# Two-layer modulated mixer network with S5 scan and block-factored feed-forward

A Trainium2 kernel in Tile, and a series of changes to it. Each change is traced through the code, then its result is given.

Layer 0 mixes the sequence with an S5 scan, a channel transform and a gated unit, and layer 1 with pooling and a gated value path; each layer ends in a feed-forward pair built from 2x2 block products. Most matmuls split each operand into a high and a low float32r part and accumulate three products in PSUM. After the scan, most of SBUF is a pool `slab` with one slot per tag (`A0` to `A15`, `W0` to `W7`, `R0` to `R7`, `Y0`, `Y1`, `T`, `E`), which successive phases reuse under new tile names through `slot` and the rotating `Slots`. Most weights are split into tiles of the four-deep tags `wh` and `wl`, many of them from staging tiles of the four-deep tag `st`. Tile derives waits from the tiles' readers and writers, so a slot passes to its next tile only when all accesses of the earlier tile are done.

## The inputs

The reference program's inputs, by name, type and shape:

~~~text
x_prompt: float32 [1, 128, 1024]
x_sample: float32 [1, 1024, 1024]
state_l0_s5_re: float32 [1, 2, 48, 64]
state_l0_s5_im: float32 [1, 2, 48, 64]
c: float32 [1, 1024]
c_ctx: float32 [1024]
l0_w_mod: float32 [1024, 6144]
l0_b_mod: float32 [6144]
l0_g_mix_pre: float32 [1024]
l0_g_mix_post: float32 [1024]
l0_g_ff_pre: float32 [1024]
l0_g_ff_post: float32 [1024]
l0_w_ff1: float32 [1024, 4096]
l0_w_ff2: float32 [4096, 1024]
l0_w_in: float32 [1024, 1024]
l0_w_out: float32 [1024, 1024]
l0_s5_lambda_re: float32 [2, 48, 64]
l0_s5_lambda_im: float32 [2, 48, 64]
l0_s5_log_dt: float32 [2, 48]
l0_s5_b_re: float32 [2, 48, 64, 16]
l0_s5_b_im: float32 [2, 48, 64, 16]
l0_s5_c_re: float32 [2, 48, 16, 64]
l0_s5_c_im: float32 [2, 48, 16, 64]
l0_s5_d: float32 [768]
l0_s5_w_glu: float32 [768, 768]
l0_s5_b_glu: float32 [768]
l0_fnet_w: float32 [4, 64, 64]
l0_fnet_b: float32 [4, 64]
l1_w_mod: float32 [1024, 6144]
l1_b_mod: float32 [6144]
l1_g_mix_pre: float32 [1024]
l1_g_mix_post: float32 [1024]
l1_g_ff_pre: float32 [1024]
l1_g_ff_post: float32 [1024]
l1_w_ff1: float32 [1024, 4096]
l1_w_ff2: float32 [4096, 1024]
l1_w_in: float32 [1024, 1536]
l1_w_out: float32 [1024, 1024]
l1_pool_w: float32 [4, 128, 128]
l1_pool_scale: float32 [512]
l1_gmlp_ln_g: float32 [512]
l1_gmlp_ln_b: float32 [512]
l1_gmlp_ws: float32 [4, 128, 128]
l1_gmlp_bs: float32 [4, 128]
~~~

## The kernel

This version passes the check below. Parts that the changes do not touch are left out, as marked.

~~~python
import math
from contextlib import ExitStack
import numpy as np
import concourse.bass as bass
import concourse.tile as tile
from concourse import mybir
F32 = mybir.dt.float32
FR = mybir.dt.float32r
I32 = mybir.dt.int32
BF16 = mybir.dt.bfloat16
AF = mybir.ActivationFunctionType
ALU = mybir.AluOpType
PSUM = bass.MemoryType.PSUM
D = 1024
NT = 9
EPS = 1e-6
G = 384
MAGIC = 12582912.0
TWO_PI_LOW = 6.2831850
HB = 12
NQ = 48
SC = 146
UC = 147
YC = 145
EARLY = 10
JSEQ = "ffffmmfffffmmmmmmmm"
AHA = (3, 7)
TB = 3
RW = 152
# ... lines 30 to 32 left out
    def __init__(self, K, *names):
        self.K, self.names, self.n = K, names, 0
    def tile(self, shape, dtype, name=None, tag=None, bufs=None):
        self.n += 1
        return slot(self.K, self.names[(self.n - 1) % len(self.names)], shape, dtype, name)
def slot(K, n, shape, dtype=F32, name=None):
    return K.slab.tile(shape, dtype, name=name or n, tag=n)
class Acts:
    def __init__(self, K):
        self.K, self.t = K, {}
    def block(self, n):
        if n // 3 not in self.t:
            self.t[n // 3] = slot(self.K, f"A{n // 3}", [128, 3, G], FR, "act")
        return self.t[n // 3][:, n % 3]
    def group(self, g):
        return [[self.block(16 * g + 8 * p + kb) for kb in range(8)] for p in range(2)]
def stage_tile(K, name="st"):
    return K.wst.tile([128, 8 * YC], F32, name=name, tag="st")
SLAB = [f"A{n}" for n in range(16)] + [f"W{n}" for n in range(8)] + [f"R{n}" for n in range(8)] + ["Y0", "Y1", "T"]
def ap_of(t, off, dims):
    return bass.AP(tensor=t.tensor, offset=t.offset + off, ap=[list(t.ap[0])] + [list(d) for d in dims])
def load_unit(K, src, n=1024, tags=("wh", "wl")):
    nc = K.nc
    st = stage_tile(K)
    nc.sync.dma_start(st[:, :n], src)
    wh = K.whp.tile([128, 1024], FR, name="wh", tag=tags[0])
    wl = K.wlp.tile([128, 1024], FR, name="wl", tag=tags[1])
    nc.scalar.activation(wh[:, :n], st[:, :n], AF.Copy)
    nc.vector.tensor_tensor(wl[:, :n], st[:, :n], wh[:, :n].bitcast(F32), op=ALU.subtract)
    return wh, wl
def mm3(nc, ps, sh, sl, mh, ml, start, stop, shared=False):
    nc.tensor.matmul(ps, sh, mh, start=start, stop=False, skip_group_check=shared)
    nc.tensor.matmul(ps, sh, ml, start=False, stop=False, skip_group_check=shared)
    nc.tensor.matmul(ps, sl, mh, start=False, stop=stop, skip_group_check=shared)
def bank(K, name, tags=None):
    tags = tags or K.bank_tags
    tag, bufs = tags[K.turn % len(tags)]
    K.turn += 1
    return K.psum.tile([128, 512], F32, name=name, tag=tag, bufs=bufs)
def mod_chunk(K, layer, ch):
    nc = K.nc
    ps = K.psum.tile([128, 512], F32, name="pmod", tag=K.mod_tag, bufs=2)
    sts = []
    for h in range(4):
        pool, tag = K.mod_pools[K.mod_turn % len(K.mod_pools)]
        K.mod_turn += 1
        st = stage_tile(K, "mst") if tag == "st" else pool.tile([128, 1024], F32, name="mst", tag=tag)
# ... lines 80 to 93 left out
def mod_cols(K, layer, piece, post, plus, half, out):
    nc = K.nc
    mrow = mod_chunk(K, layer, 2 * piece + half)
    pc = K.psum.tile([128, 512], F32, name="pmc", tag=K.mod_tag, bufs=2)
    for b in range(4):
        nc.tensor.transpose(pc[:, 128 * b:128 * b + 128], mrow[:, 128 * b:128 * b + 128], K.ident)
    bias = K.vec[layer]["b_mod"][:, 8 * piece + 4 * half:8 * piece + 4 * half + 4]
    nc.vector.tensor_reduce(out, ap_of(pc, 0, [(128, 4), (1, 2), (32, 4)]), axis=mybir.AxisListType.X, op=ALU.add)
    nc.vector.tensor_tensor(out, out, bias[:, :, None].to_broadcast([128, 4, 2]), op=ALU.add)
    if post is not None:
        nc.vector.scalar_tensor_tensor(out, out, plus, post[:, 4 * half:4 * half + 4, None].to_broadcast([128, 4, 2]),
                                       op0=ALU.add, op1=ALU.mult)
def mod_gate(K, layer, piece, post, half, dst):
    nc = K.nc
    row = K.mod_row()
    g = row[:, 128:136].rearrange("p (k s) -> p k s", s=2)
    mod_cols(K, layer, piece, post, 0.0, half, g)
    pg = K.psum.tile([128, 512], F32, name="pmg", tag=K.mod_tag, bufs=2)
    nc.tensor.transpose(pg[:8, :128], row[:, 128:136], K.ident)
    nc.scalar.activation(row[:8, :128], pg[:8, :128], AF.Copy)
    nc.sync.dma_start(dst[:, 512 * half:512 * half + 512].rearrange("s (k n) -> k s n", n=128), row[:8, :128])
def mod_jobs(K, wanted):
    jobs = []
    for layer, name, piece, what in wanted:
        if name[0] == "g":
            out = K.tc.dram_tile([2, D], F32, name=f"gate{layer}_{piece}")
        else:
            out = K.const.tile([128, 8, 2], F32, name=f"mc{layer}_{piece}")
# ... lines 122 to 130 left out
def rms_scales(K, ys):
    nc, v = K.nc, K.nc.vector
    n = len(ys)
    t = K.small.tile([128, 6, 3], F32, name="rms", tag="rms", bufs=4)
    for i, y in enumerate(ys):
        junk = K.small.tile([128, D], BF16, name="junk", tag="junk", bufs=1)
        nc.scalar.activation(junk, y, AF.Square, accum_out=t[:, 0, i:i + 1])
    t = t[:, :, :n]
    v.tensor_scalar(t[:, 1], t[:, 0], 1.0 / D, EPS, op0=ALU.mult, op1=ALU.add)
    nc.scalar.activation(t[:, 2], t[:, 1], AF.Sqrt)
    v.reciprocal(t[:, 3], t[:, 2])
    v.tensor_tensor(t[:, 4], t[:, 3], t[:, 3], op=ALU.mult)
    v.tensor_tensor(t[:, 4], t[:, 4], t[:, 1], op=ALU.mult)
    v.tensor_scalar(t[:, 4], t[:, 4], -0.5, 1.5, op0=ALU.mult, op1=ALU.add)
    v.tensor_tensor(t[:, 5], t[:, 3], t[:, 4], op=ALU.mult)
    return [t[:, 5, i:i + 1] for i in range(n)]
def group_streams(g):
    return [(0, 384, 0)] if g < 2 else [(0, 256, 0), (256, 384, 1)]
def act_tiles(K, g):
    if K.actp is None:
        return K.made.group(g)
    ts = [K.actp.tile([128, 8, G], FR, name=n, tag=n) for n in ("ah", "al")]
    return [[t[:, kb] for kb in range(8)] for t in ts]
def transpose_group(K, g, xn, scale, shift, diag=None):
    nc = K.nc
    ah, al = act_tiles(K, g)
    for kb in range(8):
# ... lines 158 to 165 left out
        tmp = K.small.tile([128, G], F32, name="tmp", tag="tmp", bufs=TB)
        for lo, hi, s in group_streams(g):
            nc.scalar.activation(tmp[:, lo:hi], ps[:, lo:hi], AF.Identity, scale=scale[:, kb, s:s + 1],
                                 bias=shift[:, kb, s:s + 1])
        if kb % 8 in AHA:
            nc.scalar.activation(ah[kb], tmp, AF.Copy)
        else:
            nc.vector.tensor_copy(ah[kb], tmp)
        nc.vector.tensor_tensor(al[kb], tmp, ah[kb].bitcast(F32), op=ALU.subtract)
    return ah, al
def mm_cm(K, g, act, w, ps, kbs=range(8)):
    ah, al = act
    wh, wl = w
    for kb in kbs:
        s = slice(128 * kb, 128 * kb + 128)
        mm3(K.nc, ps[:, :G], wh[:, s], wl[:, s], ah[kb], al[kb], kb == 0, kb == 7)
def mm_tm(K, i, act, w, ps):
    ah, al = act
    c = slice(128 * i, 128 * i + 128)
    for kb in range(8):
        wh, wl = w[kb // 2]
        s = slice(512 * (kb % 2), 512 * (kb % 2) + 512)
        K.nc.tensor.matmul(ps, ah[kb][:, c], wh[:, s], start=kb == 0, stop=False)
        K.nc.tensor.matmul(ps, ah[kb][:, c], wl[:, s], start=False, stop=False)
        K.nc.tensor.matmul(ps, al[kb][:, c], wh[:, s], start=False, stop=kb == 7)
def build(tc, A):
    nc = tc.nc
    K = Ctx()
# ... lines 194 to 197 left out
    with ExitStack() as top:
        K.const = top.enter_context(tc.tile_pool(name="const", bufs=1))
        K.small = top.enter_context(tc.tile_pool(name="small", bufs=2))
        vec = K.const.tile([128, A["vec"].shape[1]], F32, name="vec")
        nc.sync.dma_start(vec, A["vec"])
        cst = K.const.tile([128, A["cst"].shape[1]], F32, name="cst")
# ... lines 204 to 209 left out
        for layer in range(2):
            d = {}
            for name, n in VEC[layer]:
                d[name] = vec[:, o:o + n]
                o += n
            K.vec.append(d)
        csil = K.const.tile([128, 8, 32], F32, name="csil")
        nc.gpsimd.memset(csil, 0.0)
        nc.scalar.activation(csil[:, :, 0:2], vec[:, 0:16].rearrange("p (k s) -> p k s", s=2), AF.Silu)
        K.csil = csil
        K.xs = tc.dram_tile([D, D], F32, name="xs")
        K.xpd = tc.dram_tile([128, D], F32, name="xpd")
        K.wst = top.enter_context(tc.tile_pool(name="wst", bufs=4, reuse_waits="tile"))
        K.whp = top.enter_context(tc.tile_pool(name="whp", bufs=4, reuse_waits="tile"))
        K.wlp = top.enter_context(tc.tile_pool(name="wlp", bufs=4, reuse_waits="tile"))
        K.mod = [{}, {}]
        gd, yd = layer0_scan(K)
        K.psum = top.enter_context(tc.tile_pool(name="psum", bufs=1, space=PSUM, reuse_waits="tile"))
        K.bank_tags, K.side_tags = [("s0", 1), ("s1", 1), ("s2", 1)], [("t", 2)]
        K.actp = None
        K.slab = top.enter_context(tc.tile_pool(name="slab", bufs=1, reuse_waits="tile"))
        for n in SLAB:
            slot(K, n, [128, 1152], F32, "spare")
        slot(K, "E", [128, D], F32, "spare")
        mix = glu(K, gd, yd)
        for layer in range(2):
# ... lines 236 to 240 left out
def layer0_scan(K):
    tc, nc, A = K.tc, K.nc, K.A
    v = nc.vector
    with ExitStack() as ph:
        K.bank_tags, K.side_tags = [("m", 2), ("y", 2)], [("e", 2)]
        modp = ph.enter_context(tc.tile_pool(name="modp", bufs=2))
        K.mod_row = lambda: modp.tile([128, 512], F32, name="mrow", tag="mrow")
        K.mod_tag = "m"
        K.mod_pools = [(K.whp, "wh"), (K.wlp, "wl")]
        prep = ph.enter_context(tc.tile_pool(name="prep", bufs=1))
# ... lines 251 to 253 left out
        fin = prep.tile([128, 2, NQ], F32, name="fin")
        with ExitStack() as pa:
            K.psum = pa.enter_context(tc.tile_pool(name="psum_z", bufs=1, space=PSUM, reuse_waits="tile"))
            act_a = pa.enter_context(tc.tile_pool(name="acta", bufs=2, side="right", reuse_waits="tile"))
            fz = ph.enter_context(tc.tile_pool(name="fz", bufs=1, reuse_waits="tile"))
            zbs = [fz.tile([128, 1152], F32, name=f"zb{b}") for b in range(2)]
            with tc.tile_pool(name="io", bufs=1, reuse_waits="tile") as io:
                with tc.tile_pool(name="preptmp", bufs=1, side="right") as tmp:
                    s5_params(K, prep, tmp)
                    xsv = A["x_sample"].rearrange("(c s) d -> s c d", s=8)
                    xsd = K.xs.rearrange("(c s) d -> s c d", s=8)
                    def xtile(t):
                        return io.tile([128, D], F32, name=f"x{t}", tag=f"x{t % 6}")
                    for t in range(3, 6):
                        io.tile([128, D], F32, name="spare", tag=f"x{t}")
                    diag = [io.tile([128, 128], F32, name=f"diag{t}") for t in range(6)]
                    io.tile([128, 600], F32, name="spare")
                    xn = [xtile(t) for t in range(3)]
                    diag += [modp.tile([128, 128], F32, name=f"diag{t}", tag=f"diag{t}", bufs=1) for t in range(6, 9)]
                    tab = io.tile([80, 512 + 9 * 128], F32, name="postab")
                    nc.sync.dma_start(tab, A["pos"])
                    def load(g):
                        for t in range(3 * g, 3 * g + 3):
                            if g:
                                xn.append(xtile(t))
                            nc.sync.dma_start(xn[t], xsv[7 - t] if t < 8 else A["xp_perm"])
                    def keep(ts):
                        for t in ts:
                            nc.sync.dma_start(xsd[7 - t], xn[t])
                    posr = tmp.tile([128, 512], F32, name="posr")
# ... lines 284 to 313 left out
                    def transposed(g):
                        t = slice(3 * g, 3 * g + 3)
                        acts.append(transpose_group(K, g, xn[t], K.mod[0]["sc1"], K.mod[0]["sh1"], diag[t]))
# ... lines 317 to 329 left out
                K.actp = pa.enter_context(tc.tile_pool(name="actb", bufs=1, side="right", reuse_waits="tile"))
                transposed(2)
            s5t = ph.enter_context(tc.tile_pool(name="s5t", bufs=1, reuse_waits="tile"))
            for n, w_ in (("ftmp1", 576), ("er", 1024), ("bs", 64), ("cs", 64), ("xsb", 128)):
                s5t.tile([128, w_], F32, name="spare", tag=n)
            s5t.tile([128, 256], F32, name="spare", tag="bd")
            S = K.S5
            S.xd = {}
            efs, spill = {}, {}
            def tables(hb, pool, keep):
                ef = pool.tile([128, 2176], F32, name="ef", tag="ef", bufs=2 if pool is s5t else 1)
                s5_tables(K, s5t, hb, ef)
                if keep:
                    efs[hb] = ef
                else:
                    spill[hb] = tc.dram_tile([128, 2176], F32, name=f"ef{hb}")
                    nc.sync.dma_start(spill[hb], ef)
            early = list(range(2, EARLY)) + [0, 1]
            with tc.tile_pool(name="zt", bufs=2, side="right", reuse_waits="tile") as ztp:
# ... lines 349 to 362 left out
                def z_part(b, g, ps):
                    if g == 0:
                        zts[b] = ztp.tile([128, 8 * YC], F32, name="zt", tag="zt")
# ... lines 366 to 386 left out
        K.psum = ph.enter_context(tc.tile_pool(name="psum_s", bufs=1, space=PSUM, reuse_waits="tile"))
        fn_scope = ph.enter_context(ExitStack())
        fp = fn_scope.enter_context(tc.tile_pool(name="fn", bufs=1, reuse_waits="tile"))
        with tc.tile_pool(name="s5", bufs=1, side="right", reuse_waits="tile") as s5:
# ... lines 391 to 397 left out
            def inputs(hb):
                W = s5_inputs_of(K, s5, hb, zd[hb // 2])
                if hb not in efs:
                    pool = order[(hb + 1) % 3]
                    if hb in spill:
                        efs[hb] = pool.tile([128, 2176], F32, name="ef", tag="ef", bufs=2 if pool is s5t else 1)
                        nc.sync.dma_start(efs[hb], spill[hb])
                    else:
                        tables(hb, pool, True)
                W.m = s5_toeplitz(K, s5, hb)
                W.et, W.f = ef_views(efs[hb])
                return W
            W = inputs(0)
            held = None
            for hb in range(HB):
                s = s5_scan(K, s5, hb, W, fin)
                now = (hb, W, s, gd[hb // 2])
                if hb + 1 < HB:
                    W = inputs(hb + 1)
# ... lines 417 to 424 left out
def fnet_jobs(K, fp, zbs, yd):
    nc, A = K.nc, K.A
    v = nc.vector
    cd = fp.tile([128, 256], F32, name="cd")
    nc.sync.dma_start(cd, A["dft_ch"])
    pt = fp.tile([128, 256], F32, name="pt")
# ... lines 431 to 433 left out
    sign = fp.tile([128, 2], F32, name="sign")
    for k in range(2):
        nc.scalar.activation(sign[:, k:k + 1], K.ident[:, 0:1], AF.Copy, scale=0.0, bias=(1.0 - 2.0 * k) / 256)
    def channels(i):
        ps = K.psum.tile([128, 512], F32, name="pab", tag="e", bufs=2)
        for b in range(2):
            nc.tensor.matmul(ps[:, 256 * b:256 * b + 256], zbs[b][:, 128 * i:128 * i + 128], cd,
                             start=b == 0, stop=True, skip_group_check=True)
        return ps
    def step(par, n):
        i = 2 * n + 1 - par
        if n == 0:
            for b in range(2):
                acc[b] = K.psum.tile([128, 512], F32, name=f"pacc{b}", tag="m", bufs=2)
        tab = K.whp.tile([128, 1024], FR, name="wh", tag="wh")
# ... lines 449 to 452 left out
        ah = fp.tile([128, 512], FR, name="fah", tag="fah", bufs=1)
        al = fp.tile([128, 512], FR, name="fal", tag="fal", bufs=1)
# ... lines 455 to 468 left out
        for b in range(2):
            raw = fp.tile([128, 512], F32, name="fraw", tag="fal", bufs=1)
            nc.scalar.activation(raw, acc[b], AF.Copy)
            if par == 0:
                even[b] = pm = fp.tile([128, 512], F32, name=f"fe{b}")
            else:
                pm = fp.tile([128, 512], F32, name="fo", tag="fah", bufs=1)
# ... lines 476 to 482 left out
            for h, (op, rop) in enumerate(((ALU.add, ALU.subtract), (ALU.subtract, ALU.add))):
                y = fp.tile([128, 512], F32, name="fy", tag="fy", bufs=1)
# ... lines 485 to 487 left out
    def prompt():
        ps = channels(8)
        ab = fp.tile([128, 512], F32, name="fab", tag="fal", bufs=1)
        nc.scalar.activation(ab, ps, AF.Copy)
        pp = K.psum.tile([128, 512], F32, name="ppr", tag="e", bufs=2)
# ... lines 493 to 497 left out
        yp = fp.tile([128, 2, 128], F32, name="fyp", tag="fy", bufs=1)
# ... lines 499 to 502 left out
def nat(gt, g):
    v = gt.rearrange("p (t c) -> p c t", c=YC)
    if g < 2:
        return [(0, v[:, 48 * g:48 * g + 48])]
    return [(0, v[:, 96:128]), (256, v[:, 129:145])]
def glu(K, gd, yd):
# ... lines 509 to 512 left out
    if True:
        where = Slots(K, *(f"R{n}" for n in range(8)), "Y0", "Y1", "T", "W7")
        gh, gl = [], []
        for g in range(3):
            for out, name in ((gh, "gh"), (gl, "gl")):
                parts = [where.tile([128, 3, G], FR, name) for _ in range(2)]
# ... lines 519 to 533 left out
        for b in range(2):
            yb = stage_tile(K, "gt")
            nc.sync.dma_start(yb[:, :1152], yd[b])
            for g in range(3):
# ... lines 538 to 540 left out
                tmp = K.small.tile([128, G], F32, name="tmp", tag="tmp", bufs=TB)
                ah, al = acts[g]
                nc.scalar.activation(ah[6 + b], ps[:, :G], AF.Identity, bias=bias)
                v.tensor_scalar(tmp, ps[:, :G], bias, None, op0=ALU.add)
                v.tensor_tensor(al[6 + b], tmp, ah[6 + b].bitcast(F32), op=ALU.subtract)
        for o in range(6):
            wh, wl = load_unit(K, A["w_glu"][o], 768)
            for g in range(3):
# ... lines 549 to 553 left out
                sig = misc[:, G * k:G * k + G]
                nc.scalar.activation(sig, ps[:, :G], AF.Sigmoid, bias=K.vec[0]["b_glu"][:, o:o + 1])
                gg = ggs[:, k]
                nc.gpsimd.tensor_tensor(gg, gh[g][o].bitcast(F32), gl[g][o].bitcast(F32), op=ALU.add)
                v.tensor_tensor(gg, gg, sig, op=ALU.mult)
                ah, al = acts[g]
                nc.scalar.activation(ah[o], gg, AF.Copy)
                v.tensor_tensor(al[o], gg, ah[o].bitcast(F32), op=ALU.subtract)
    return acts
def norm_load(K, layer, which, s, t):
    gate = K.mod[layer]["gt1" if which == 0 else "gt2"]
    K.nc.sync.dma_start(t, gate[s:s + 1, :].to_broadcast([128, D]))
    return t
def add_normed(K, layer, which, gt, tiles, ys):
    nc, A = K.nc, K.A
    v = nc.vector
    last = layer == 1 and which == 1
    rs = [r for y in ys for r in rms_scales(K, [y])] if last else rms_scales(K, ys)
    xts = []
    for t, y in zip(tiles, ys):
        xt = stage_tile(K, "xr")[:, :D]
        xts.append(xt)
        if t == 8:
            nc.sync.dma_start(xt, A["x_prompt"] if layer == 0 and which == 0 else K.xpd)
        else:
            nc.sync.dma_start(xt, K.xs[128 * t:128 * t + 128, :])
        v.tensor_tensor(y, y, gt[int(t == 8)], op=ALU.mult)
    for t, y, xt, r in zip(tiles, ys, xts, rs):
        if last:
            out = A["out_p"] if t == 8 else A["out_s"][128 * t:128 * t + 128, :]
# ... lines 584 to 587 left out
    if last:
        return
    for y, r in zip(ys, rms_scales(K, ys)):
        v.tensor_scalar(y, y, r, None, op0=ALU.mult)
XQ = {}
for _ks, _ns in (([(j, i, p) for i in (1, 2) for j in (0, 1) for p in "hl"], [f"A{n}" for n in range(8)]),
                 ([(0, 6, "h"), (0, 6, "l"), (1, 6, "h"), (0, 5, "h"), (0, 5, "l"), (0, 7, "h"), (0, 7, "l"), (0, 3, "h")],
                  [f"A{n}" for n in range(8, 16)]),
                 ([(0, 3, "l"), (0, 4, "h"), (0, 4, "l")], ["W0", "W1", "W2"]),
                 ([(1, 6, "l"), (1, 5, "h"), (1, 5, "l")], ["Y0", "Y1", "T"]),
                 ([(1, 7, "h"), (1, 7, "l"), (1, 3, "h"), (1, 3, "l")], ["R0", "R1", "R2", "R3"]),
                 ([(1, 4, "h"), (1, 4, "l")], ["R5", "R7"])):
    XQ.update(zip(_ks, _ns))
def raw_tile(K, t, y, raw, scale, shift):
    nc = K.nc
    v = nc.vector
    for kh in range(2):
        ps = bank(K, "ptr", K.side_tags)
        for k in range(4):
            nc.tensor.transpose(ps[:, 128 * k:128 * k + 128], y[:, 512 * kh + 128 * k:512 * kh + 128 * k + 128], K.ident)
        for k in range(4):
            kb = 4 * kh + k
            if t == 8:
                for j in range(2):
                    for b in range(2):
                        nc.scalar.activation(raw[j][2 * kh + b][:, k, 256:288],
                                             ps[:, 128 * k + 64 * j + 32 * b:128 * k + 64 * j + 32 * b + 32],
                                             AF.Identity, scale=scale[:, kb, 1:2], bias=shift[:, kb, 1:2])
                continue
            o = raw[t // 4][2 * kh + t % 4 // 2][:, k, 128 * (t % 2):128 * (t % 2) + 128]
            x = ps[:, 128 * k:128 * k + 128]
            if k % 2:
                v.tensor_scalar(o, x, scale[:, kb, 0:1], shift[:, kb, 0:1], op0=ALU.mult, op1=ALU.add)
            else:
                nc.scalar.activation(o, x, AF.Identity, scale=scale[:, kb, 0:1], bias=shift[:, kb, 0:1])
def factors(K, j, raw, xq):
    nc = K.nc
    v = nc.vector
    b11, b12, b21, b22 = raw
    def split(i, x):
        h, l = xq[j][i] = [slot(K, XQ[j, i, p], [128, 4, 288], FR, f"x{j}{i}{p}") for p in "hl"]
        if i == 1:
            nc.scalar.activation(h, x, AF.Copy, scale=-1.0)
            v.scalar_tensor_tensor(l, x, -1.0, h.bitcast(F32), op0=ALU.mult, op1=ALU.subtract)
        else:
            nc.scalar.activation(h, x, AF.Copy)
            v.tensor_tensor(l, x, h.bitcast(F32), op=ALU.subtract)
    split(1, b11)
    split(2, b21)
    v.tensor_tensor(b11, b11, b12, op=ALU.subtract)
    split(5, b11)
    v.tensor_tensor(b11, b11, b22, op=ALU.add)
    split(6, b11)
    v.tensor_tensor(b12, b12, b22, op=ALU.subtract)
    split(7, b12)
    split(3, b22)
    v.tensor_tensor(b21, b21, b11, op=ALU.subtract)
    split(4, b21)
def mixer_out(K, layer, acts):
    nc, A = K.nc, K.A
    raw = [[slot(K, f"R{4 * j + n}", [128, 4, 288], F32, "raw") for n in range(4)] for j in range(2)]
    yp = Slots(K, "Y0", "Y1", "E")
    m = K.mod[layer]
    w = [[load_unit(K, A[f"w_out{layer}"][0, n]) for n in range(4)], []]
    whp, wlp = K.whp, K.wlp
    K.whp = K.wlp = Slots(K, *(f"W{n}" for n in range(8)))
    for n in range(4):
        w[1].append(load_unit(K, A[f"w_out{layer}"][1, n]))
    K.whp, K.wlp = whp, wlp
    gt = norm_load(K, layer, 0, 0, slot(K, "T", [128, D], F32, "gt"))
    y = {}
    for t, h in [(t, h) for h in range(2) for t in range(3)] + [(t, h) for t in (3, 8, 4, 5, 6, 7) for h in range(2)]:
        if h == 0:
            y[t] = yp.tile([128, D], F32, "y")
# ... lines 662 to 664 left out
        if h == 1:
            g = norm_load(K, layer, 0, 1, stage_tile(K, "gt")[:, :D]) if t == 8 else gt
            add_normed(K, layer, 0, {int(t == 8): g}, [t], [y[t]])
            raw_tile(K, t, y[t], raw, m["sc2"], m["sh2"])
    xq = [{}, {}]
    for j in range(2):
        factors(K, j, raw[j], xq)
    return xq
def ff_up(K, layer, xq, jobs):
# ... lines 674 to 678 left out
    K.mod_row = lambda: hs.tile([128, 512], F32, "mrow")
# ... lines 680 to 682 left out
    def pair(p):
# ... lines 684 to 689 left out
        ps = {x: K.psum.tile([128, 2, 512], F32, name=f"pu{x}", tag=f"s{(k + p) % 3}", bufs=1)
# ... lines 691 to 694 left out
        def split(i, x):
            if half[0] is None:
                half[0] = [pl.tile([128, 1024], FR, name=n, tag=n) for pl, n in ((K.whp, "wh"), (K.wlp, "wl"))]
                w[i] = [t[:, :512] for t in half[0]]
            else:
                w[i] = [t[:, 512:] for t in half[0]]
                half[0] = None
            wh, wl = w[i]
            nc.scalar.activation(wh, x, AF.Copy)
            v.tensor_tensor(wl, x, wh.bitcast(F32), op=ALU.subtract)
# ... lines 705 to 722 left out
        def product(x, i, start, js):
            if i not in w:
                weights(i)
            wh, wl = w[i]
            for j in js:
                h, l = xq[j][i]
                for kb in range(4):
                    s = slice(128 * kb, 128 * kb + 128)
                    mm3(nc, ps[x][:, j, :288], wh[:, s], wl[:, s], h[:, kb], l[:, kb], start and kb == 0, kb == 3, True)
        c, q = divmod(p, 4)
        def store(i, x):
            nc.sync.dma_start(hd[c][q, :, i - 1, :], x)
        def store_prompt(n, half, h):
            nc.sync.dma_start(hp[c][:, 2 * q + n, :, half], h[:, :, 256:288])
        main = lambda h: h[:, :, 0:256]
        cs = {1: ca[:, 0], 2: ca[:, 1], 5: cb[:, :576].rearrange("p (j c) -> p j c", j=2)}
        hh = {}
        for ks in ((11, 22), (12, 21)):
            x = hp2.tile([128, 2, 2, 288], F32, "h")
# ... lines 742 to 745 left out
            def copied(x, k):
                nc.scalar.activation(cs[k][:, g], part(x), AF.Copy)
            def hidden(k, x, c):
                h = hh[k][:, g]
                v.tensor_tensor(h, part(x), cs[c][:, g], op=ALU.subtract)
                v.scalar_tensor_tensor(h, h, 0.0, h, op0=ALU.max, op1=ALU.mult)
# ... lines 752 to 781 left out
        rt = [hs.tile([128, 2, 512], F32, "hsum") for _ in range(2)]
        vw = lambda t: t.rearrange("p (j c) -> p j c", j=2)
        def rsum(i, a, b, op):
            r[i] = rt[i in (4, 7)][:, i in (6, 4)]
            v.tensor_tensor(vw(r[i]), a, b, op=op)
            store(i, r[i])
# ... lines 788 to 797 left out
ZQ = {2: 0, 4: 1, 3: 2, 5: 3}
ZC = {1: ((6, 1, 6, ALU.add),), 7: ((7, 6, 7, ALU.add), (6, 5, 6, ALU.subtract), (5, 7, 5, ALU.subtract)),
      4: ((4, 7, 4, ALU.add),), 3: ((3, 3, 6, ALU.add),), 2: ((2, 2, 1, ALU.subtract),)}
def ff_down(K, layer, hd, hp):
    tc, nc, A = K.tc, K.nc, K.A
    v = nc.vector
    zq = {(a, b, n): slot(K, f"W{4 * a + 2 * b + n}", [128, 2, 512], F32, "z") for a in range(2) for b in range(2)
          for n in range(2)}
    zr = [slot(K, f"R{n}", [128, 2, 512], F32, "zr") for n in range(6)]
    zpr = slot(K, "R6", [128, 2, 512], F32, "zpr")
    def zk(a, b, i):
        if i in ZQ:
            return zq[a, b, ZQ[i] // 2][:, ZQ[i] % 2]
        n = 3 * (2 * a + b) + (1, 6, 7).index(i)
        return zr[n // 2][:, n % 2]
    hq = Slots(K, *(f"A{n}" for n in range(6)))
    hraw = Slots(K, "A6", "A7", "A8")
    pp = Slots(K, "A9", "A10")
    up, up7 = Slots(K, "Y0", "Y1"), Slots(K, "T")
    w2p = Slots(K, *(f"A{n}" for n in range(11, 16)))
    loads = [0]
    def weight_tile():
        loads[0] += 1
        if loads[0] % 8 < 3:
            return stage_tile(K, "raw")[:, :1024].rearrange("p (q n) -> p q n", q=2)
        return w2p.tile([128, 2, 512], F32, "raw")
    turn = 0
    for c in range(4):
        nq = (2, 2 if c < 3 else 1)
        nb = 2 * sum(nq)
        hpt = stage_tile(K, "hpt")[:, :1024].rearrange("p (b n) -> p b n", b=8)
        nc.sync.dma_start(hpt[:, :nb], hp[c][:, :nb].rearrange("p b j h n -> p b (j h n)"))
        hph = pp.tile([128, 8, 128], FR, name="hph", tag="hph")
        hpl = pp.tile([128, 8, 128], FR, name="hpl", tag="hpl")
        nc.scalar.activation(hph[:, :nb], hpt[:, :nb], AF.Copy)
        v.tensor_tensor(hpl[:, :nb], hpt[:, :nb], hph[:, :nb].bitcast(F32), op=ALU.subtract)
        ppr = [K.psum.tile([128, 512], F32, name="ppr", tag="t", bufs=2) for _ in range(2)]
        us = [up.tile([128, 2, 512], F32, "u") for _ in range(2)]
        quads = {}
        def quad(s, o, k):
            if (s, o, k) not in quads:
                x = quads[s, o, k] = weight_tile()
                b = 8 * c + 4 * s + k
                nc.sync.dma_start(x[:, :nq[s]], A[f"w_ff2_{layer}"][b:b + 2 * nq[s] - 1:2, :, 512 * o:512 * o + 512]
                                  .rearrange("b p n -> p b n"))
            return quads[s, o, k][:, :nq[s]]
        for i in (5, 0, 6, 1, 7, 4, 3, 2):
            ps = []
            if i:
                for a in range(2):
                    ps.append(K.psum.tile([128, 2, 512], F32, name="pz", tag=f"s{turn % 3}", bufs=1))
                    turn += 1
            for s in range(2):
# ... lines 851 to 856 left out
                elif i == 7:
                    u = up7.tile([128, 2, 512], F32, "u")[:, :n]
# ... lines 859 to 861 left out
                wh = K.whp.tile([128, 1024], FR, name="wh", tag="wh").rearrange("p (q n) -> p q n", q=2)[:, :n]
                wl = K.wlp.tile([128, 1024], FR, name="wl", tag="wl").rearrange("p (q n) -> p q n", q=2)[:, :n]
                nc.scalar.activation(wh, w, AF.Copy)
                v.tensor_tensor(wl, w, wh.bitcast(F32), op=ALU.subtract)
                if plain:
                    o, k = plain
                    for q in range(n):
                        b = 4 * s + 2 * q + k
                        first = i in (1, 0) and s == 0 and q == 0
                        end = i in (2, 4) and s == 1 and q == n - 1
                        nc.tensor.matmul(ppr[o], hph[:, b], wh[:, q], start=first, stop=False, skip_group_check=True)
                        nc.tensor.matmul(ppr[o], hph[:, b], wl[:, q], start=False, stop=False, skip_group_check=True)
                        nc.tensor.matmul(ppr[o], hpl[:, b], wh[:, q], start=False, stop=end, skip_group_check=True)
                if not i:
                    continue
                x = hraw.tile([128, 2, 512], F32, name="hr", tag="hr", bufs=3)[:, :n]
                nc.sync.dma_start(x, hd[c][2 * s:2 * s + n, :, i - 1, :].rearrange("q p n -> p q n"))
                hh = hq.tile([128, 2, 512], FR, name="hh", tag="hh", bufs=3)[:, :n]
                hl = hq.tile([128, 2, 512], FR, name="hl", tag="hl", bufs=3)[:, :n]
                if i == 1:
                    nc.scalar.activation(hh, x, AF.Copy, scale=-1.0)
                    v.scalar_tensor_tensor(hl, x, -1.0, hh.bitcast(F32), op0=ALU.mult, op1=ALU.subtract)
                else:
                    nc.scalar.activation(hh, x, AF.Copy)
                    v.tensor_tensor(hl, x, hh.bitcast(F32), op=ALU.subtract)
                for tp in range(4):
                    t = slice(128 * tp, 128 * tp + 128)
                    o = ps[tp // 2][:, tp % 2]
                    for q in range(n):
                        nc.tensor.matmul(o, hh[:, q, t], wh[:, q], start=s == 0 and q == 0, stop=False)
                        nc.tensor.matmul(o, hh[:, q, t], wl[:, q], start=False, stop=False)
                        nc.tensor.matmul(o, hl[:, q, t], wh[:, q], start=False, stop=s == 1 and q == n - 1)
            for a in range(2 if i else 0):
                for b in range(2):
# ... lines 896 to 927 left out
    for tiles in ((2, 0, 1), (3, 4, 5), (8, 6, 7)) if layer == 0 else ((2,), (3,), (6,), (7,), (8,), (0,), (1,), (4,), (5,)):
        for t in tiles:
            a, half, b = t // 4, t % 4 // 2, t % 2
            po = K.psum.tile([128, 2, 512], F32, name="pz", tag=f"s{turn % 3}", bufs=1)
# ... lines 932 to 953 left out
def layer1_mixer(K, acts):
    tc, nc, A = K.tc, K.nc, K.A
    v = nc.vector
    V = K.vec[1]
# ... lines 958 to 962 left out
    if True:
# ... lines 964 to 975 left out
        for b in range(4):
            w = load_unit(K, A["w_in1"][b])
            zt = [zs.tile([128, 1040], F32, "zp"), misc[:, 608 + 144 * (b % 2):752 + 144 * (b % 2)]]
            for x, n in zip(zt, (1024, 128)):
                nc.gpsimd.memset(x[:, 0:8], 0.0)
                nc.gpsimd.memset(x[:, 8 + n:16 + n], 0.0)
            for g in range(3):
                ps = bank(K, "pzp")
# ... lines 984 to 989 left out
            for s, n in enumerate((1024, 128)):
                cur, m = zt[s], n + 16
                ws = ws2.tile([128, 1040], F32, "wsum") if s == 0 else misc2[:, b % 2]
# ... lines 993 to 1001 left out
                ends = misc[:, 576 + 16 * s:592 + 16 * s].rearrange("p (k x) -> p k x", k=2)
                for k, x in enumerate((0, n - h)):
                    v.tensor_tensor(ends[:, k, :h], s0[:, x:x + h], inv[:, b, 8 * k:8 * k + h], op=ALU.mult)
                    v.tensor_tensor(u0[:, x:x + h], ends[:, k, :h], u0[:, x:x + h], op=ALU.subtract)
            for g in range(3):
                ps = bank(K, "ppw", K.side_tags)
                for lo, hi, s in group_streams(g):
                    o = 8 if s else 8 + G * g + lo
                    nc.tensor.matmul(ps[:, lo:hi], pw[:, b], zt[s][:, o:o + hi - lo], start=lo == 0, stop=True,
                                     skip_group_check=True)
                nc.scalar.activation(mx[g][b], ps[:, :G], AF.Copy, scale=V["pool_scale"][:, b:b + 1])
    if True:
        m0, m1 = (slot(K, n, [128, 1152], F32, "misc") for n in ("R7", "R6"))
        bc = [m0[:, 0:512], m0[:, 512:1024], m1[:, 0:512]]
        for k in range(3):
            nc.sync.dma_start(bc[k], A["gm_rows"][:, k].to_broadcast([128, 512]))
        ws = m1[:, 512:1024].rearrange("p (h q) -> p h q", h=4)
        nc.sync.dma_start(ws, A["gm_ws"])
        w = [load_unit(K, A["w_in1v"][n]) for n in range(4)]
        out = []
        def values(g):
            vts = []
            mm = (m0, m1)[g % 2]
            mv = mm[:, 1024:1048].rearrange("p (k x) -> p k x", x=2)
            vt2 = [slot(K, n, [128, 2, 4, 128], F32, "vt") for n in (("W6", "R0"), ("W7", "R1"))[g % 2]]
            for i in range(3):
                ps = bank(K, "pvv")
                mm_tm(K, i, acts[g], w, ps)
                vt = vt2[i // 2][:, i % 2]
                nc.scalar.activation(vt.rearrange("p h d -> p (h d)"), ps, AF.Gelu_apprx_tanh)
                st = mm[:, 1096:1120].rearrange("p (h x) -> p h x", x=6)
                for h in range(4):
                    v.bn_stats(st[:, h], vt[:, h])
                    v.bn_aggr(mv[:, 4 * i + h], st[:, h])
                vts.append(vt)
            rs = mm[:, 1048:1096].rearrange("p (k x) -> p k x", x=12)
            v.tensor_scalar(rs[:, 0], mv[:, :, 1], EPS, None, op0=ALU.add)
            nc.scalar.activation(rs[:, 1], rs[:, 0], AF.Sqrt)
            v.reciprocal(rs[:, 1], rs[:, 1])
            v.tensor_tensor(rs[:, 2], rs[:, 1], rs[:, 1], op=ALU.mult)
            v.tensor_tensor(rs[:, 2], rs[:, 2], rs[:, 0], op=ALU.mult)
            v.tensor_scalar(rs[:, 2], rs[:, 2], -0.5, 1.5, op0=ALU.mult, op1=ALU.add)
            v.tensor_tensor(rs[:, 3], rs[:, 1], rs[:, 2], op=ALU.mult)
            return vts, mv, rs
        svt = Slots(K, "T")
        def gated(g, vts, mv, rs):
            tmps = svt.tile([128, 2, 4, 128], F32, "svt")
            for i in range(3):
                vt = vts[i]
                c = slice(128 * i, 128 * i + 128)
                for h in range(4):
                    k = 4 * i + h
                    v.tensor_scalar(vt[:, h], vt[:, h], mv[:, k, 0:1], rs[:, 3, k:k + 1], op0=ALU.subtract, op1=ALU.mult)
                v2 = vt.rearrange("p h d -> p (h d)")
                v.tensor_tensor(v2, v2, bc[0], op=ALU.mult)
                v.tensor_tensor(v2, v2, bc[1], op=ALU.add)
                sv = bank(K, "psv", K.side_tags)
                for h in range(4):
                    nc.tensor.matmul(sv[:, 128 * h:128 * h + 128], vt[:, h], ws[:, h], start=h == 0, stop=True,
                                     skip_group_check=True)
                tmp = tmps[:, i % 2]
                v.tensor_tensor(tmp.rearrange("p h q -> p (h q)"), sv, bc[2], op=ALU.add)
                for k in range(2):
                    o = mp[g][2 + k][:, :, c]
                    v.tensor_tensor(o, o, tmp[:, 2 * k:2 * k + 2], op=ALU.mult)
            ah, al = made.group(g)
            for kb in range(8):
                nc.scalar.activation(ah[kb], mx[g][kb], AF.Copy)
                v.tensor_tensor(al[kb], mx[g][kb], ah[kb].bitcast(F32), op=ALU.subtract)
            out.append((ah, al))
        held = values(0)
        for g in range(3):
            nxt = values(g + 1) if g < 2 else None
            gated(g, *held)
            held = nxt
    return out
def exp_parts(K, pool, x, n):
    nc = K.nc
    T = lambda name, dt=F32: pool.tile([128, n], dt, name=name, tag=name)
# ... lines 1081 to 1096 left out
def s5_params(K, prep, tmp):
    nc, A = K.nc, K.A
    S = K.S5 = Ctx()
    S.col = prep.tile([128, 5, NQ], F32, name="s5col")
    nc.sync.dma_start(S.col, A["s5_col"])
    S.ntab = tmp.tile([128, 2, 34], F32, name="ntab")
    nc.sync.dma_start(S.ntab, A["s5_n"])
def s5_inputs(K, prep, tmp):
    nc, A, S = K.nc, K.A, K.S5
    S.b_in = tmp.tile([128, 2, NQ, 16], F32, name="s5b")
    nc.sync.dma_start(S.b_in, A["s5_b"])
    S.c = prep.tile([128, 2, NQ, 16], F32, name="s5c")
    nc.sync.dma_start(S.c, A["s5_c"])
    S.d = prep.tile([64, HB], F32, name="s5d")
    K.last_load = nc.sync.dma_start(S.d, A["s5_d"])
def s5_prep(K, prep, tmp):
# ... lines 1113 to 1116 left out
    S.bb = bb = prep.tile([128, 2, NQ, 16], F32, name="s5bb")
    fe = prep.tile([128, 2, NQ, 10], F32, name="s5fe")
    rr = prep.tile([128, 2, NQ, 24], F32, name="s5rr")
    S.fe, S.rr = fe, rr
    S.rho = prep.tile([128, NQ], F32, name="s5rho")
    T = lambda name, n=NQ: tmp.tile([128, n], F32, name=name, tag=name)
# ... lines 1123 to 1149 left out
    for dst, n0, n, q in ((fe, 0, 10, 0), (fe, 0, 10, 24), (rr, 10, 24, 0), (rr, 10, 24, 24)):
        ta = tmp.tile([128, 24, n], F32, name="ta", tag="ta")
        tb = tmp.tile([128, 24, n], F32, name="tb", tag="tb")
# ... lines 1153 to 1158 left out
        tr = tmp.tile([128, 24, n], F32, name="tr", tag="tr")
# ... lines 1160 to 1171 left out
    mp = tmp.tile([128, NQ, 9], F32, name="mp")
# ... lines 1173 to 1201 left out
    with K.tc.issue_after(K.last_diag.ins):
        bt = tmp.tile([128, NQ, 16], F32, name="bt")
# ... lines 1204 to 1208 left out
    S.fd = prep.tile([128, NQ, 10], F32, name="s5fd")
    v.tensor_tensor(S.fd, fe[:, 1], fe[:, 0], op=ALU.subtract)
    v.tensor_tensor(fe[:, 1], fe[:, 0], fe[:, 1], op=ALU.add)
def s5_tables(K, pool, hb, ef):
# ... lines 1213 to 1216 left out
    def T(shape, name, bufs=1):
        return pool.tile(shape, F32, name=name, tag=name, bufs=bufs)
# ... lines 1219 to 1233 left out
    for ri in range(2):
        ps = K.psum.tile([128, 512], F32, name="pet", tag="e", bufs=2)
# ... lines 1236 to 1250 left out
    px = K.psum.tile([128, 512], F32, name="px", tag="e", bufs=2)
# ... lines 1252 to 1268 left out
def ef_views(ef):
    return (ef[:, 0:1024].rearrange("p (r q x) -> p r q x", r=2, q=4),
            ef[:, 1024:2176].rearrange("p (r q x) -> p r q x", r=2, q=4))
def s5_inputs_of(K, pool, hb, zd):
# ... lines 1273 to 1276 left out
    W = Ctx()
    def T(shape, name, bufs):
        return pool.tile(shape, F32, name=name, tag=name, bufs=bufs)
# ... lines 1280 to 1304 left out
def s5_toeplitz(K, pool, hb):
    nc = K.nc
    xd = K.S5.xd[hb]
    m = pool.tile([128, 4, 128], F32, name="m", tag="m", bufs=3)
    for g in range(4):
        src = bass.AP(tensor=xd.tensor, offset=xd.offset + g * 16 * 240, ap=[[16, 8], [240, 16], [1, 128]])
        nc.sync.dma_start(m[:, g, :], src)
    return m
def s5_scan(K, pool, hb, W, fin):
# ... lines 1314 to 1317 left out
    def T(shape, name, bufs=1):
        return pool.tile(shape, F32, name=name, tag=name, bufs=bufs)
    vx = T([128, 2, 4, SC], "xp", 3)
    for d in range(2):
        pv = K.psum.tile([128, 2, 512], F32, name="pv", tag="v", bufs=1)
# ... lines 1323 to 1336 left out
    def rotated(x):
        for k in range(2):
            v.tensor_tensor(t[:, k], R[:, k:k + 1].to_broadcast([128, 2, 4, SC]), x, op=ALU.mult)
# ... lines 1340 to 1353 left out
def s5_out(K, pool, hb, W, s, gd):
# ... lines 1355 to 1357 left out
    yg = pool.tile([128, 4, YC], F32, name="yg", tag="yg", bufs=2)
    py = [K.psum.tile([128, 512], F32, name=f"py{par}", tag="y", bufs=2) for par in range(2)]
# ... lines 1360 to 1378 left out
VEC = (
# ... lines 1380 to 1382 left out
def cols(a):
    a = np.asarray(a)
    return np.ascontiguousarray(a.reshape(-1, 128).T)
def units_cm(w):
    w = np.asarray(w)
    k, n = w.shape
    return np.ascontiguousarray(w.reshape(k // 128, 128, n // 128, 128).transpose(2, 1, 0, 3)).reshape(n // 128, 128, k)
def bits12(x):
    m, e = np.frexp(x)
    return np.ldexp(np.round(m * 4096.0) / 4096.0, e).astype(np.float32)
# ... lines 1393 to 1418 left out
    def emb(n):
        ang = np.arange(n, dtype=np.float32)[:, None] * omega[None]
        ang = ang.astype(np.float64)
        return np.concatenate([np.sin(ang), np.cos(ang)], 1).astype(np.float32)
# ... lines 1423 to 1431 left out
    def q_cols(x):
        return np.asarray(x).reshape(2, HB, 2, 2, 64, -1).transpose(3, 4, 1, 0, 2, 5).reshape(128, NQ, -1)
# ... lines 1434 to 1469 left out
    def units_tm(w):
        w = np.asarray(w)
        n = w.shape[1] // 512
        return np.ascontiguousarray(w.reshape(4, 2, 128, n, 512).transpose(3, 0, 2, 1, 4)).reshape(n, 4, 128, 1024)
# ... lines 1474 to 1491 left out
_OUTS = {"out_p": (128, 1024), "out_s": (1024, 1024), "out_state": (128, 2, NQ)}
def kernel(**inputs):
# ... lines 1494 to 1499 left out
    for name, x in arrays.items():
        feed[f"in_{name}_dram"] = x
        aps[name] = nc.dram_tensor(f"in_{name}_dram", x.shape, mybir.dt.from_np(x.dtype), kind="ExternalInput").ap()
    for name, shape in _OUTS.items():
        aps[name] = nc.dram_tensor(f"{name}_dram", shape, F32, kind="ExternalOutput").ap()
# ... lines 1505 to 1512 left out
~~~

## The check

Each version is built for the chip and then run in the instruction-level simulator with its race detector on. The run must end, and the outputs must be finite and agree with the reference within bounds. A version can fail by a data race (a PSUM bank conflict among them), a semaphore race, a deadlock, NaN or inf, wrong values, a read of memory that it has not written, or a refusal by the build. The simulator fills memory that was never written with NaN and refuses most reads of bytes that still belong to an earlier tile. Tile gives a tile its slot at its first write; tiles of one tag take their slots in the order in which the code first writes them, while other ready work may be reordered; a deadlock over slots is found when the kernel is built.

## Change 1, to the kernel above

~~~diff
--- before.py
+++ after.py
@@ -855,7 +855,7 @@
                 elif i in (6, 3):
                     v.tensor_tensor(u, u, quad(s, 0, int(i == 3)), op=ALU.add)
                 elif i == 7:
-                    u = up7.tile([128, 2, 512], F32, "u")[:, :n]
+                    u = up.tile([128, 2, 512], F32, "u")[:, :n]
                     v.tensor_tensor(u, quad(s, 0, 0), quad(s, 1, 0), op=ALU.add)
                 plain = {1: (0, 0), 2: (0, 1), 0: (1, 0), 4: (1, 1)}.get(i)
                 w = quad(s, *plain) if plain else u
~~~

The `i == 7` weight sum in `ff_down` now takes its tile from `up`, which rotates over `Y0` and `Y1`, instead of from `up7` on `T`. Two things are to be checked: whether the `us` tiles have had their last read when the `i == 7` tiles take slots from `up`, and whether the next `c` draws its `us` pair from slots whose `i == 7` readers come earlier in the code.

At `c == 0` the fresh `up` has made no draw, so the two `us` tiles take `Y0` and `Y1`, and `slab` has `bufs=1`. The loop runs `i` through 5, 0, 6, 1, 7, 4, 3, 2. Draws three and four, at `i == 7`, fall on `Y0` for `s == 0` and `Y1` for `s == 1`. The branch `elif i in (6, 3)` adds into `u` in place, so the sums carried in the `us` pair are read again at `i == 3`, after 7. The pair has not had its last read.

The circle is this. The `i == 7`, `s == 0` sum waits for `Y0`. `Y0` is freed only after `us[0]` is read at `i == 3`, where `plain` is `None`, `w` is `u`, and `nc.scalar.activation(wh, w, AF.Copy)` reads it into a tile of tag `wh`. Tiles of that tag are first written in code order, and the `i == 7` one comes earlier. It is filled from the very `u` that waits for `Y0`.

Four draws per `c` over two names do restart each pair on `Y0`, after the `i == 7` conversions in the code. That place is sound but never reached: the build cannot place the first `i == 7` tile.

Verdict: it deadlocks.

Result: the version deadlocked.

~~~text
DeadlockException: Deadlock detected!
Tile raw_10320 (needed by I-10321, InstDMACopy from kernel.py::841) is waiting for a slot of tag 'st' of pool 'wst' (bufs=4); all of that tag's slots are held by hpt_10308, raw_10180, raw_9708, raw_9710.
Tile raw_10359 (needed by I-10360, InstDMACopy from kernel.py::841) is waiting for a slot of tag 'A11' of pool 'slab' (bufs=1); all of that tag's slots are held by raw_9747.
Tile raw_10361 (needed by I-10362, InstDMACopy from kernel.py::841) is waiting for a slot of tag 'A12' of pool 'slab' (bufs=1); all of that tag's slots are held by raw_9749.
Tile raw_10424 (needed by I-10425, InstDMACopy from kernel.py::841) is waiting for a slot of tag 'A13' of pool 'slab' (bufs=1); all of that tag's slots are held by raw_9812.
[cut]
~~~

## Change 2, to the kernel above

~~~diff
--- before.py
+++ after.py
@@ -813,7 +813,7 @@
     hq = Slots(K, *(f"A{n}" for n in range(6)))
     hraw = Slots(K, "A6", "A7", "A8")
     pp = Slots(K, "A9", "A10")
-    up, up7 = Slots(K, "Y0", "Y1"), Slots(K, "T")
+    up = Slots(K, "Y0", "Y1", "T")
     w2p = Slots(K, *(f"A{n}" for n in range(11, 16)))
     loads = [0]
     def weight_tile():
@@ -855,7 +855,7 @@
                 elif i in (6, 3):
                     v.tensor_tensor(u, u, quad(s, 0, int(i == 3)), op=ALU.add)
                 elif i == 7:
-                    u = up7.tile([128, 2, 512], F32, "u")[:, :n]
+                    u = up.tile([128, 2, 512], F32, "u")[:, :n]
                     v.tensor_tensor(u, quad(s, 0, 0), quad(s, 1, 0), op=ALU.add)
                 plain = {1: (0, 0), 2: (0, 1), 0: (1, 0), 4: (1, 1)}.get(i)
                 w = quad(s, *plain) if plain else u
~~~

The two `Slots` objects `up` and `up7` in `ff_down` become one, `up`, rotating over `Y0`, `Y1` and `T`, and the `i == 7` sum draws from it. Two things are to be checked: whether each `i == 7` tile, for both values of `s`, lands on a slot whose earlier tile has no read left, and whether the rotation's starting point at each `c` keeps the `us` pair intact until its last use.

Each `c` makes four draws from three names. At `c == 0` the `us` pair takes `Y0` and `Y1`, the `i == 7` tile for `s == 0` takes `T`, and the one for `s == 1` wraps to `Y0`. `T` collides with neither sum. `Y0` holds `us[0]`, and the branch `elif i in (6, 3)` updates `u` in place at `i == 3`, which follows 7 in the order 5, 0, 6, 1, 7, 4, 3, 2. So `us[0]` still has reads to come.

With one slot per tag, the `s == 1` sum waits for `us[0]` to be released. That needs its `i == 3` conversion, where `w` is `u` and `nc.scalar.activation(wh, w, AF.Copy)` first writes a `wh` tile. Tag `wh` is first written in code order, so the `wh` tile of `i == 7`, `s == 1` must come before, and its source is the tile still waiting for `Y0`. The circle is closed.

The starting point moves by 4 mod 3 = 1: at `c == 1` the pair is `Y1`, `T` and the `i == 7` tiles are `Y0`, `Y1`, so `s == 1` meets `us[0]` again. The build already stops in `c == 0`.

Verdict: it deadlocks.

Result: the version deadlocked.

~~~text
DeadlockException: Deadlock detected!
Tile raw_10359 (needed by I-10360, InstDMACopy from kernel.py::841) is waiting for a slot of tag 'A11' of pool 'slab' (bufs=1); all of that tag's slots are held by raw_9747.
Tile raw_10361 (needed by I-10362, InstDMACopy from kernel.py::841) is waiting for a slot of tag 'A12' of pool 'slab' (bufs=1); all of that tag's slots are held by raw_9749.
Tile raw_10461 (needed by I-10462, InstDMACopy from kernel.py::841) is waiting for a slot of tag 'A14' of pool 'slab' (bufs=1); all of that tag's slots are held by raw_9849.
Tile raw_10755 (needed by I-10756, InstDMACopy from kernel.py::841) is waiting for a slot of tag 'A15' of pool 'slab' (bufs=1); all of that tag's slots are held by raw_10143.
[cut]
~~~

## Change 3, to the kernel above

~~~diff
--- before.py
+++ after.py
@@ -1018,12 +1018,12 @@
         ws = m1[:, 512:1024].rearrange("p (h q) -> p h q", h=4)
         nc.sync.dma_start(ws, A["gm_ws"])
         w = [load_unit(K, A["w_in1v"][n]) for n in range(4)]
-        out = []
+        out = [None] * 3
         def values(g):
             vts = []
-            mm = (m0, m1)[g % 2]
+            mm = (m0, m1)[g // 2]
             mv = mm[:, 1024:1048].rearrange("p (k x) -> p k x", x=2)
-            vt2 = [slot(K, n, [128, 2, 4, 128], F32, "vt") for n in (("W6", "R0"), ("W7", "R1"))[g % 2]]
+            vt2 = [slot(K, n, [128, 2, 4, 128], F32, "vt") for n in (("W6", "R0"), ("W7", "R1"))[g // 2]]
             for i in range(3):
                 ps = bank(K, "pvv")
                 mm_tm(K, i, acts[g], w, ps)
@@ -1068,10 +1068,10 @@
             for kb in range(8):
                 nc.scalar.activation(ah[kb], mx[g][kb], AF.Copy)
                 v.tensor_tensor(al[kb], mx[g][kb], ah[kb].bitcast(F32), op=ALU.subtract)
-            out.append((ah, al))
+            out[g] = ah, al
         held = values(0)
-        for g in range(3):
-            nxt = values(g + 1) if g < 2 else None
+        for g in (0, 2, 1):
+            nxt = values({0: 2, 2: 1}[g]) if g != 1 else None
             gated(g, *held)
             held = nxt
     return out
~~~

The value and gating steps of `layer1_mixer` now run over the groups in the order 0, 2, 1, with buffers picked by `g // 2` and `out` filled by index. Two things are to be checked: whether `m0`, `W6` and `R0` are done with group 0 when `values(1)` writes them, and whether every read of `acts` precedes, in code order, the first write of a `made` tile in its slot.

The calls run `values(0)`, `values(2)`, `gated(0)`, `values(1)`, `gated(2)`, `gated(1)`. `g // 2` gives groups 0 and 1 `m0`, `W6`, `R0`, and group 2 `m1`, `W7`, `R1`. `gated(0)` makes the last reads of its `vt`, `mv` and `rs` ahead of `values(1)` in the code, so the new `vt` tiles and the rewrite of columns 1024:1120 of `m0` wait on those reads. The constants stay in columns 0:1024. Group 2's buffers are untouched by `values(1)`.

`Acts.block` puts block `n` on `A{n // 3}`: group 0 spans `A0` to `A5`, group 1 `A5` to `A10`, group 2 `A10` to `A15`. On `A10`, `values(1)` reads blocks 30 and 31 before `gated(2)` writes 32. On `A5` the code order is reversed: `gated(0)` writes block 15, `al[7]`, before `values(1)` reads 16 and 17.

That write waits for the older `A5` tile. The remaining readers are the `mm_tm` matmuls of `values(1)`, which need `w`, `acts[1]` and three banks that the Gelu reads of `values(2)` free. None needs block 15, so they go ahead and no circle forms. `out[g]` keeps group order.

Verdict: it passes the check.

Result: the version passed the check.

## Change 4, to the kernel above

~~~diff
--- before.py
+++ after.py
@@ -589,34 +589,28 @@
         return
     for y, r in zip(ys, rms_scales(K, ys)):
         v.tensor_scalar(y, y, r, None, op0=ALU.mult)
+PLACE = {t: (n // 4, n % 4 // 2, n % 2) for n, t in enumerate((0, 1, 2, 6, 7, 3, 4, 5))}
 XQ = {}
-for _ks, _ns in (([(j, i, p) for i in (1, 2) for j in (0, 1) for p in "hl"], [f"A{n}" for n in range(8)]),
-                 ([(0, 6, "h"), (0, 6, "l"), (1, 6, "h"), (0, 5, "h"), (0, 5, "l"), (0, 7, "h"), (0, 7, "l"), (0, 3, "h")],
-                  [f"A{n}" for n in range(8, 16)]),
-                 ([(0, 3, "l"), (0, 4, "h"), (0, 4, "l")], ["W0", "W1", "W2"]),
-                 ([(1, 6, "l"), (1, 5, "h"), (1, 5, "l")], ["Y0", "Y1", "T"]),
-                 ([(1, 7, "h"), (1, 7, "l"), (1, 3, "h"), (1, 3, "l")], ["R0", "R1", "R2", "R3"]),
-                 ([(1, 4, "h"), (1, 4, "l")], ["R5", "R7"])):
-    XQ.update(zip(_ks, _ns))
-def raw_tile(K, t, y, raw, scale, shift):
+for _j, _ns in ((0, "A0 A1 A2 A3 A4 A11 A12 A13 A14 A15 R1 R0 R3 W0"),
+                (1, "A5 A6 A7 A8 A9 A10 W1 W2 Y0 Y1 T R2 R5 R7")):
+    XQ.update(zip([(_j, i, p) for i in (1, 2, 5, 6, 7, 3, 4) for p in "hl"], _ns.split()))
+def raw_tile(K, t, y, raw, scale, shift, both=False):
     nc = K.nc
     v = nc.vector
+    tmp = stage_tile(K, "praw")[:, :1024].rearrange("p (k n) -> p k n", k=8) if t == 8 else None
     for kh in range(2):
         ps = bank(K, "ptr", K.side_tags)
         for k in range(4):
             nc.tensor.transpose(ps[:, 128 * k:128 * k + 128], y[:, 512 * kh + 128 * k:512 * kh + 128 * k + 128], K.ident)
         for k in range(4):
             kb = 4 * kh + k
+            x = ps[:, 128 * k:128 * k + 128]
             if t == 8:
-                for j in range(2):
-                    for b in range(2):
-                        nc.scalar.activation(raw[j][2 * kh + b][:, k, 256:288],
-                                             ps[:, 128 * k + 64 * j + 32 * b:128 * k + 64 * j + 32 * b + 32],
-                                             AF.Identity, scale=scale[:, kb, 1:2], bias=shift[:, kb, 1:2])
+                nc.scalar.activation(tmp[:, kb], x, AF.Identity, scale=scale[:, kb, 1:2], bias=shift[:, kb, 1:2])
                 continue
-            o = raw[t // 4][2 * kh + t % 4 // 2][:, k, 128 * (t % 2):128 * (t % 2) + 128]
-            x = ps[:, 128 * k:128 * k + 128]
-            if k % 2:
+            j, half, b = PLACE[t]
+            o = raw[j][2 * kh + half][:, k, 128 * b:128 * b + 128]
+            if both and k % 2:
                 v.tensor_scalar(o, x, scale[:, kb, 0:1], shift[:, kb, 0:1], op0=ALU.mult, op1=ALU.add)
             else:
                 nc.scalar.activation(o, x, AF.Identity, scale=scale[:, kb, 0:1], bias=shift[:, kb, 0:1])
~~~

`XQ` is rebuilt with a new slot order, `raw_tile` places sample tiles through `PLACE`, and tile 8 goes to a staging tile `tmp` instead of `raw`. Two things are to be checked: whether columns 256:288 of every `raw` block are written before `factors` reads them, and whether each slot `XQ` assigns holds no `raw` block that `factors` reads after that slot's first write.

Each `raw` block is `[128, 4, 288]`. Sample tiles write `128 * b:128 * b + 128` with `b` 0 or 1, so the eight tiles fill columns 0:256 only. Columns 256:288 were written by the tile 8 activation into `raw[j][2 * kh + b][:, k, 256:288]`. That activation now targets `tmp`, a local of `raw_tile` that nothing reads and that is not returned.

In layer 0, `factors` starts with `split(1, b11)`, whose `nc.scalar.activation(h, x, AF.Copy, scale=-1.0)` reads all 4 x 288 columns of `raw[0][0]` on `R0`. The first draw of `where` in `glu` put a `gh` tile on `R0`, 1152 columns wide, so the unwritten columns still belong to it. The read is refused there; a chip would feed stale `gh` values into the prompt columns.

`XQ` places `(0, 3, "l")` on `R0`, and `b21` minus `b11` still reads `R0` after `split(3, b22)`. That write merely waits, since the subtraction needs neither part of it. A second fault is in `PLACE`: tile 6 goes to (0, 1, 1), which `ff_down` decodes by `t // 4, t % 4 // 2, t % 2` as tile 3. `factors` runs earlier, so the unwritten columns are met first.

Verdict: it reads memory that it has not written, or goes out of bounds.

Result: the version read memory that it had not written, or went out of bounds.

~~~text
RuntimeError: Attempt to read data for sbuf tensor raw_4608 (id: 580) accessed memory that's potentially conflicting with
  - gh_4025 (line 39, 
~~~
